# A change to a kernel

A Trainium2 kernel in raw Bass. Each change is traced through the code before it is run; then its result is given, and at the end why.

## The inputs

From the reference program:

~~~python
D_MODEL = 1024
BATCH = 1
SEQ = 256
DEPTH = 2
CHUNK = 64
N_MIXERS = 2
MLSTM_HEADS = 4
MLSTM_DK = 128
MLSTM_DV = 256
CONV_W = 4
POOL_WINDOWS = (2, 4, 8, 16)
POOL_GROUPS = 4
POOL_GW = D_MODEL // POOL_GROUPS
MEM_LEN = 256
XATTN_HEADS = 4
XATTN_HD = D_MODEL // XATTN_HEADS
D_FF = 4 * D_MODEL
N_A = (DEPTH + 1) // 2
N_B = DEPTH // 2
ALPHA = (2 * DEPTH) ** 0.25
BETA = (8 * DEPTH) ** -0.25
LN_EPS = 1e-5
DEPTH_2 = 1
N_DIFF_HEADS = 4
DIFF_HEAD_DIM = 64
DIFF_WIDTH = N_DIFF_HEADS * 2 * DIFF_HEAD_DIM
N_MLA_HEADS = 4
MLA_NOPE_DIM = 128
MLA_ROPE_DIM = 64
MLA_QK_DIM = MLA_NOPE_DIM + MLA_ROPE_DIM
MLA_V_DIM = 128
MLA_Q_RANK = 384
MLA_KV_RANK = 256
MLA_WIDTH = N_MLA_HEADS * MLA_V_DIM
MIX_WIDTH = DIFF_WIDTH + MLA_WIDTH
IN_WIDTH = 3 * DIFF_WIDTH + MLA_Q_RANK + MLA_KV_RANK + MLA_ROPE_DIM
IN_SPLITS = [DIFF_WIDTH, 2 * DIFF_WIDTH, 3 * DIFF_WIDTH,
             3 * DIFF_WIDTH + MLA_Q_RANK, 3 * DIFF_WIDTH + MLA_Q_RANK + MLA_KV_RANK]
N_MOD = 6
EPS = 1e-6
def setup_inputs(seed=0):
    out = dict(first_inputs(seed))
    for name, value in second_inputs(seed + 1).items():
        if name != "x":
            out[name + "_2"] = value
    return out
def setup_inputs(seed=0):
    import zlib
    import numpy as np
    out = dict(_drawn_inputs(seed))
    spreads = {}
    factors = {'mlstm_norm_g': 8.0,
     'pool_scale': 8.0,
     'mlp_b1': 6.071,
     'mlp_b2': 3.276,
     'lambda_q1_2': 3.104,
     'g_q_lat_2': 4.933}
    for name, (base, spread) in spreads.items():
        noise = np.random.default_rng([zlib.crc32(name.encode()), seed]).standard_normal(out[name].shape)
        drawn = base * np.exp(spread * noise) if base else spread * noise
        out[name] = __import__('jax').numpy.asarray(drawn.astype(out[name].dtype))
    for name, factor in factors.items():
        out[name] = (out[name] * factor).astype(out[name].dtype)
    return out
~~~

## The kernel

This version passes the check below. Parts that the changes do not touch are left out, as marked.

~~~python
import math
from contextlib import ExitStack
import numpy as np
import concourse.bass as bass
from concourse import mybir
F32 = mybir.dt.float32
F32R = mybir.dt.float32r
ACT = mybir.ActivationFunctionType
ALU = mybir.AluOpType
AX = mybir.AxisListType.X
ALPHA = 4 ** 0.25
LN_EPS = 1e-5
EPS = 1e-6
NEG = -1e30
NR = 4
NS = 4
CH = 2048
# ... lines 18 to 22 left out
class Count:
    known = False
    def __init__(self, sem):
        self.sem, self.at, self.n = sem, {}, 0
    def add(self, key):
        self.n += 1
        assert self.at.setdefault(key, self.n) == self.n, key
        return self.sem
# ... lines 31 to 33 left out
class Steps:
    def __init__(self, sem):
        self.sem, self.n = sem, 0
    def add(self):
        self.n += 1
        return self.sem
# ... lines 40 to 42 left out
    def then_inc(self, sem, by=1):
        return self
    def __getattr__(self, name):
        return lambda *a, **k: self
def chunk_list(I):
# ... lines 48 to 50 left out
    def add(name, src, a, b):
        out.append((name, src, a, b))
# ... lines 53 to 65 left out
    ada = [(k, c) for k in range(8) for c in range(3)]
# ... lines 67 to 117 left out
def build_program(nc, I, out):
    ctx = ExitStack()
    with ctx:
        def sb(name, shape, dt=F32):
            return ctx.enter_context(nc.sbuf_tensor(name, shape, dt))
        def sem(name):
            return ctx.enter_context(nc.semaphore(name))
        counts = []
        def count(name):
            counts.append(Count(sem(name)))
            return counts[-1]
        RAW = [sb(f"raw{i}", [128, CH]) for i in range(NR)]
        WH = [sb(f"wh{i}", [128, CH], F32R) for i in range(NS)]
        WL = [sb(f"wl{i}", [128, CH], F32R) for i in range(NS)]
        X = sb("X", [128, 2, 1024])
        U = sb("U", [128, 2, 1024])
        S = sb("S", [128, 8, 256])
        XH = sb("XH", [128, 8, 256], F32R)
        XL = sb("XL", [128, 8, 256], F32R)
# ... lines 137 to 147 left out
        YB = [ctx.enter_context(nc.psum_tensor(f"YB{i}", [128, 512], F32)) for i in range(4)]
        WB = [ctx.enter_context(nc.psum_tensor(f"WB{i}", [128, 512], F32)) for i in range(4)]
# ... lines 150 to 157 left out
        halves = lambda w: w.rearrange("p (f c) -> p f c", f=2)
# ... lines 159 to 183 left out
        PB = [TMP[:, 1024 + 512 * n:1536 + 512 * n] for n in range(2)]
# ... lines 185 to 197 left out
        PTS = [Uf[:, 1536:1920], AR[:, 5504:5888]]
# ... lines 199 to 213 left out
        LB = BV[1][:, 640:896].rearrange("p (n c) -> p n c", n=4)
        LAM = cols("lam", 4)
        JX = {"mix": [KV[:, 2048:3072], KV[:, 3072:4096]]}
        JX["ffn"] = JX["out"] = [AR[:, 0:1024], AR[:, 1024:2048]]
# ... lines 218 to 224 stand in the diff
        landed = lambda n: (s_raw[n % NR], 16 * (n // NR + 1))
        ends, freed, bank_of, bv_of = {}, {}, {}, {}
        d_idn, d_rows, d_gates, d_tab, d_mem, d_mod, d_wm, d_tb, d_lam, d_out0, d_out1 = (
            sem("in_" + n) for n in "idn rows gates tab mem mod wm tb lam out0 out1".split())
        d_x = [sem(f"in_x{t}") for t in range(2)]
        d_bv = [sem(f"in_bv{n}") for n in range(2)]
        w_hi, w_lo, w_ada, w_pool = (count(n) for n in "w_hi w_lo w_ada w_pool".split())
        pe_turn, pe_front, pe_mlstm, pe_rows, pe_xa, pe_mlp, pe_pool, pe_mod, pe_mix, pe_ffn = (
# ... lines 233 to 240 stand in the diff
        def tensor(e):
            used, holder = [0], [None] * 4
            def bank(key):
                i = used[0] % 4
# ... lines 245 to 250 left out
            def fm(m, a, b, off, o, xh=XH, xl=XL, hi=None, lo=None):
                H, L = WH[m % NS], WL[m % NS]
                at = lambda k: slice(k * b + off, k * b + off + 128)
                e.wait_ge(*w_hi[m])
                for k in range(a):
                    if hi:
                        hi(k)
                    e.matmul(o, H[:, at(k)], xh[:, k, :], start=k == 0, stop=False)
                e.wait_ge(*w_lo[m])
# ... lines 260 to 266 left out
            def tm(m, a, b, c0, c1, o, t, k0, start, stop, xh=XH, xl=XL, hi=None, lo=None, pick=None, amid=None):
                tk = slice(128 * t, 128 * t + 128)
                pick = pick or (lambda w, k: w[:, k * b + c0:k * b + c1])
                H, L = WH[m % NS], WL[m % NS]
                e.wait_ge(*w_hi[m])
                for k in range(a):
                    if hi:
                        hi(k)
                    e.matmul(o, xh[:, k0 + k, tk], pick(H, k), start=start and k == 0, stop=False)
                if amid:
                    amid()
                e.wait_ge(*w_lo[m])
                for k in range(a):
                    e.matmul(o, xh[:, k0 + k, tk], pick(L, k), start=False, stop=False)
                for k in range(a):
                    if lo:
                        lo(k)
                    f = e.matmul(o, xl[:, k0 + k, tk], pick(H, k), start=False, stop=stop and k == a - 1)
                return f
# ... lines 286 to 306 left out
            def pair(s, names, cnt, free):
# ... lines 308 to 316 left out
                def first(n, t):
                    hi = ln_hi(s, t) if n == 0 else None
# ... lines 319 to 360 left out
            for j in range(4):
                m, W = M["in", j], bank(("in", j))
                for f in range(2):
                    p = fm(m, 8, 256, 128 * f, W[:, 256 * f:256 * f + 256],
                           hi=x_hi if j == f == 0 else None, lo=x_lo if j == f == 0 else None)
# ... lines 366 to 415 left out
            def keys(j):
                m, W = M["mk", j], bank(("mk", j))
                for f in range(2):
                    p = fm(m, 8, 256, 128 * f, W[:, 256 * f:256 * f + 256],
                           hi=mt_hi if j == f == 0 else None, lo=mt_lo if j == f == 0 else None)
                p.then_inc(pe_mlstm.add(("mk", j)))
                ends[m] = pe_mlstm["mk", j]
# ... lines 423 to 499 left out
            def xattn(i, s, after):
# ... lines 501 to 518 left out
                def turned(h):
                    W = bank(("xt", i, h))
                    P = halves(PB[h % 2])
# ... lines 522 to 563 left out
            def mlp(i, s, late=None):
                def x(j):
                    return (halves(FH[j % 2]), halves(FL[j % 2]), 0, lambda t, k: e.wait_ge(*act_mlp["h", i, j]),
                            lambda t, k: e.wait_ge(*dve_mlp["h", i, j]))
                def free(t, nb):
                    return act_mlp["ct", i, nb] if t == 0 else dve_ln["u", s, t, nb]
                def up(j):
# ... lines 571 to 574 left out
                    ends[m] = pe_mlp["w1", i, j]
                def down(js):
                    rows(f"w2{i}", js[0], [("w2", i, n) for n in js], [x(n) for n in js], js[0] == 0, js[-1] == 15,
                         free if js[0] == 0 else None)
                pair(s, [("w1", i, 0), ("w1", i, 1)], pe_mlp, lambda n: dve_ln["u", s, 0, n])
# ... lines 580 to 586 left out
                if late:
                    late()
                down([14, 15])
            xattn(0, "00", "01")
            mlp(0, "01")
# ... lines 592 to 598 stand in the diff
                        e.wait_ge(*dve_ln["x", "02", t, k // 4])
                    o = ws[k // 2][:, 256 * (k % 2):256 * (k % 2) + 256]
                    if t == 0:
                        p = e.matmul(o[:, 0:128], X[:, 0, 128 * k:128 * k + 128], wm(k // 2, 0, 128),
                                     start=True, stop=True)
# ... lines 604 to 607 left out
                                     start=False, stop=True)
                    if k % 2:
                        p.then_inc(pe_pool.add((t, k // 2)))
                for g in range(4):
                    if g % 2 == 0:
# ... lines 613 to 624 stand in the diff
                for k in range(16):
                    c = 24 * n + k
                    p = e.matmul(o[:, 2 * k:2 * k + 2], MOD[:, 128 * c:128 * c + 128], ONE[:, 0:2], start=True, stop=True)
                p.then_inc(pe_mod.add(("mc", n)))
            def late():
                e.wait_ge(*w_ada[N["ada", 7, 2]])
                e.wait_ge(*dve_mod["one"])
                modulation(0, bank("mod"))
            mlp(1, "11", late)
            for n in range(2):
                for h in range(2):
                    if n == h == 1:
                        ln_turn("mix", 0, 0)
                        ln_turn("mix", 0, 1)
                    e.wait_ge(*dve_ln["u", "12", n, h])
                    src = (2048, 5120)[n] + 512 * h
                    e.matmul(YB[2 * n + h][:, :], ONE, MOD[:, src:src + 512], start=True, stop=True
# ... lines 642 to 644 left out
            def latent(name, width, Y, t, free, amid=None):
                e.wait_ge(*free)
                for kh in range(2):
                    m = M[name, kh]
                    new = name == "kl"
                    p = tm(m, 4, width, 0, width, Y[:, 0:width], t, 4 * kh, kh == 0, kh == 1,
                           hi=ln_hi("mix", t, 4 * kh) if new else None, lo=ln_lo("mix", t, 4 * kh) if new else None,
# ... lines 652 to 734 left out
            def diff_v(h):
                W, P = bank(("do", h)), PTS[h % 2]
# ... lines 737 to 762 left out
            def mla_v(h):
                W, P = bank(("mo", h)), PTS[h % 2]
# ... lines 765 to 770 left out
            def xo(b):
                if b < 2:
                    hi = lambda t, k: e.wait_ge(*act_mix["xd", b])
                    lo = lambda t, k: e.wait_ge(*dve_mix["xd", b])
                else:
                    hi = lambda t, k: e.wait_ge(*act_mix["mo", 2 * b - 4 + k])
                    lo = lambda t, k: e.wait_ge(*dve_mix["mo", 2 * b - 4 + k])
# ... lines 778 to 802 left out
            def down(js):
                def free(t, nb):
                    return dve_mix["gated", 1, nb] if t else dve_ffn["u", 0] if nb else act_ffn["g", 0]
                rows("down", js[0], [("down", n) for n in js],
                     [(halves(FH[n % 2]), halves(FL[n % 2]), 0, lambda t, k, n=n: e.wait_ge(*act_ffn["h", n]),
                       lambda t, k, n=n: e.wait_ge(*dve_ffn["h", n])) for n in js], js[0] == 0, js[-1] == 10,
# ... lines 809 to 820 left out
        def scalar(e):
            at, steps_ = [0], Steps(act_own)
            def hi_to(m):
                while at[0] < len(mms) and at[0] <= m:
                    k = at[0]
                    at[0] += 1
                    n = mms[k]
                    name, _, a, b = chunks[n]
                    raw, w = RAW[n % NR], WH[k % NS]
# ... lines 830 to 837 stand in the diff
                    else:
                        f = e.copy(w[:, 0:a * b], raw[:, 0:a * b])
                    f.then_inc(w_hi.add(k))
            def wait_own():
                e.wait_ge(*steps_.now())
            def blocks(key, q, t, n, cnt, wait, H=XH, L=XL):
                e.wait_ge(*wait)
                w = bank_of.get(key, WB[0])[:, 0:128 * n].rearrange("p (k c) -> p k c", k=n)
                e.copy(H[:, 4 * q:4 * q + n, 128 * t:128 * t + 128], w).then_inc(cnt.add(key))
            for t in range(2):
                for q in range(2):
                    blocks(("x", t, q), q, t, 4, act_front, pe_turn["x", t, q])
                if t == 0:
                    hi_to(0)
            for j in range(4):
                hi_to(M["in", j] + 3)
                W = bank_of.get(("in", j), WB[0])
                e.wait_ge(*pe_front["in", j])
                e.copy(QP[:, 2 * j:2 * j + 2, 3:259], halves(W[:, :])).then_inc(act_front.add(("qp", j)))
                freed["in", j] = act_front["qp", j]
                if j == 0:
                    W = bank_of.get("cols", WB[0])
                    e.wait_ge(*pe_front["cols"])
                    e.copy(PC[:, :], W[:, 0:278]).then_inc(act_front.add("pc"))
                    freed["cols"] = act_front["pc"]
                    e.wait_ge(d_gates, 48)
                    e.wait_ge(*dve_zero["gates"])
                    e.copy(GH[:, :, 0:4], GRAW[:, :, 0:4])
                    e.copy(GH[:, :, 32:36], GRAW[:, :, 4:8]).then_inc(act_front.add("gates"))
                if j == 2:
                    e.wait_ge(*dve_front["abs"])
                    e.activation(G[3], G[2], ACT.Exp, scale=-1.0).then_inc(steps_.add())
                    wait_own()
                    e.activation(G[4], G[3], ACT.Ln, bias=1.0).then_inc(act_front.add("ln"))
            e.wait_ge(*dve_front["bM"])
            e.activation(GT[32:36, :], G[2], ACT.Exp, scale=-1.0).then_inc(act_front.add("em"))
            e.activation(CACT, PC[:, C_C:C_C + 8], ACT.Silu).then_inc(act_front.add("cact"))
            e.wait_ge(*dve_zero["v1"])
            for j in range(4):
# ... lines 877 to 886 left out
                if j == 0 or j == 2:
                    e.wait_ge(*dve_front["conv", j // 2 * 2 + 1])
# ... lines 889 to 899 left out
            for q in range(4):
                if q == 2:
                    e.wait_ge(*dve_front["mem", 1])
                e.copy(XH[:, 2 * q:2 * q + 2, :], S[:, 2 * q:2 * q + 2, :]).then_inc(act_mlstm.add(("mt", q)))
            def keys(j):
                hi_to(M["mk", j] + 3)
                W = bank_of.get(("mk", j), WB[0])
                e.wait_ge(*pe_mlstm["mk", j])
                e.copy(KT[:, 2 * j:2 * j + 2, :], halves(W[:, :])).then_inc(act_mlstm.add(("mk", j)))
                freed["mk", j] = act_mlstm["mk", j]
            def head_a(h):
                D = DT[h % 2]
                if h == 0:
                    e.wait_ge(*dve_front["uc"])
                e.wait_ge(*dve_mlstm["d", h])
# ... lines 915 to 917 left out
            def head_c(h):
                for t in range(2):
                    Y, w = YB[(2 * h + t) % 4], cols(("hc", h, t), 4)
                    e.wait_ge(*dve_mlstm["den", h, t])
                    e.activation(JK, Y[:, 0:256], ACT.Square, scale=w[:, 1:2], accum_out=w[:, 2:3]
                                 ).then_inc(act_mlstm.add(("sq", h, t)))
            def mem_values(j):
                hi_to(M["mv", j, 1] + 3)
                for t in range(2):
                    W = bank_of.get(("mv", j, t), WB[0])
# ... lines 928 to 936 stand in the diff
            head_a(2)
            head_c(1)
            keys(3)
            head_a(3)
            head_c(2)
            def y_blocks(q):
                for t in range(2):
                    W = bank_of.get(("y", t, q), WB[0])
                    e.wait_ge(*pe_turn["y", t, q])
                    for n in range(4):
                        k = 4 * q + n
                        f = e.activation((XH[:, k] if q else YH[:, k])[:, 128 * t:128 * t + 128],
# ... lines 949 to 958 left out
            def norm(s, g, b, between):
                for t in range(2):
                    tk = slice(128 * t, 128 * t + 128)
                    for q in range(4):
# ... lines 963 to 965 left out
                        e.wait_ge(*pe_turn["ln", s, t, q])
# ... lines 967 to 972 left out
                        e.copy(XH[:, 2 * q:2 * q + 2, tk], S[:, 2 * q:2 * q + 2, tk]
                               ).then_inc(act_ln.add(("hi", s, t, q)))
                    if t == 0:
                        between()
            def ln(i, j, m):
                s = f"{i}{j}"
                for t in range(2):
                    for h in range(2):
                        W = bank_of.get(("ln", s, t, h), WB[0])
                        e.wait_ge(*pe_turn["ln", s, t, h])
                        e.copy(XH[:, 4 * h:4 * h + 4, 128 * t:128 * t + 128],
                               W[:, :].rearrange("p (k c) -> p k c", k=4)).then_inc(act_ln.add(("hi", s, t, h)))
                    if t == 0:
                        hi_to(m)
# ... lines 987 to 1043 left out
            def mlp(i, R0):
                pair_out([("w1", i, 0), ("w1", i, 1)], act_mlp, i)
                for j in range(16):
# ... lines 1047 to 1058 left out
                    if j > 1:
                        e.wait_ge(*dve_mlp["h", i, j - 2])
                    e.activation(RS, R, ACT.Square).then_inc(act_mlp.add(("s", i, j)))
                    if j > 1:
                        hi_to(M["w2", i, j - 2] + 3)
                        e.wait_ge(*ends.get(M["w2", i, j - 2], (act_own, 1)))
                    e.wait_ge(*act_mlp["s", i, j])
                    e.copy(FH[j % 2], RS).then_inc(act_mlp.add(("h", i, j)))
                hi_to(M["w2", i, 14] + 3)
            ln(0, 0, M["wout", 3] + 3)
            xattn(0)
            ln(0, 1, M["wo", 0, 3] + 3)
            mlp(0, TMP)
            for t in range(2):
                tk = slice(128 * t, 128 * t + 128)
# ... lines 1074 to 1083 stand in the diff
            def rms_half(s, t, h):
                cs = slice(512 * h, 512 * h + 512)
                e.activation(JX[s][t][:, cs], X[:, t, cs], ACT.Square, scale=1 / 32, accum_out=cols(("rms", s, t), 4)[:, h:h + 1]
                             ).then_inc(act_ln.add(("ms", s, t, h)))
            def gate_rows(n, h):
                e.wait_ge(*pe_mod["g", n, h])
                e.copy(GB[:, n, 512 * h:512 * h + 512], YB[2 * n + h][:, :]).then_inc(act_mod.add(("g", n, h)))
            def mix_half(t):
                for h in range(2):
                    e.wait_ge(*dve_ln["x", "12", t, h])
                    rms_half("mix", t, h)
            def mix_between():
                gate_rows(1, 1)
                hi_to(M["w2", 1, 15] + 4)
# ... lines 1098 to 1102 left out
            e.wait_ge(*dve_mod["mc", 0])
# ... lines 1104 to 1122 left out
            def dv(kh):
                hi_to(M["dv", kh] + 3)
                if kh == 1:
                    for t in range(2):
                        e.wait_ge(*pe_mix["dv", t])
                        e.copy(DV[:, t, :], YB[t][:, :]).then_inc(act_mix.add(("dv", t)))
# ... lines 1129 to 1242 left out
            def high(j):
                e.wait_ge(*dve_ffn["u", j])
                if j > 1:
                    e.wait_ge(*ends.get(M["down", j - 2], (act_own, 1)))
                e.copy(FH[j % 2], SU[j % 2]).then_inc(act_ffn.add(("h", j)))
            hi_to(M["gate", 0] + 3)
            e.wait_ge(*pe_ffn["pair", "gate", 0])
            e.activation(SG[0], YB[0][:, :], ACT.Silu).then_inc(act_ffn.add(("g", 0)))
# ... lines 1251 to 1254 left out
            e.copy(FH[0], W[:, :]).then_inc(act_ffn.add(("h", 0)))
# ... lines 1256 to 1264 left out
            for t in range(2):
                for h in range(2):
                    e.wait_ge(*dve_ffn["gated", t, h])
                    rms_half("out", t, h)
                cs = slice(512, 1024)
                e.wait_ge(*dve_ffn["out", t, 1])
                e.dma_start(out[0, 128 * t:128 * t + 128, cs], U[:, t, cs]).then_inc(d_out1, 16)
        def vector(e):
# ... lines 1273 to 1276 left out
            def lo_to(m):
                while at[0] < len(chunks) and at[1] <= m:
                    n = at[0]
                    at[0] += 1
                    name, _, a, b = chunks[n]
                    raw = RAW[n % NR]
                    if name[0] == "ada":
                        _, k, c = name
                        acc = MOD[:, 2048 * c:2048 * c + 2048]
                        e.wait_ge(*landed(n))
                        if k == 0 and c == 0:
                            e.wait_ge(*act_front["cact"])
                            e.wait_ge(d_mod, 16)
                        if k > 0:
# ... lines 1291 to 1296 stand in the diff
                    H, L = WH[m_ % NS], WL[m_ % NS]
                    e.wait_ge(*w_hi[m_])
                    if name[0] == "qup":
                        for (h, s), (l, _) in zip(qup_parts(H, raw), qup_parts(L, raw)):
                            f = e.tensor_tensor(l, s, h.bitcast(F32), ALU.subtract)
                    else:
                        f = e.tensor_tensor(L[:, 0:a * b], raw[:, 0:a * b], H[:, 0:a * b].bitcast(F32), ALU.subtract)
                    f.then_inc(w_lo.add(m_))
            e.memset(GH.bitcast(F32), 0.0)
            e.memset(GL.bitcast(F32), 0.0).then_inc(dve_zero.add("gates"))
            e.memset(QP[:, :, 0:3], 0.0).then_inc(dve_zero.add("qp"))
            e.memset(V1[:, :, :, 256:258], 1.0).then_inc(dve_zero.add("v1"))
            e.memset(GT[0:64, :], 0.0).then_inc(dve_zero.add("gt"))
            for t in range(2):
                for q in range(2):
                    W = bank_of.get(("x", t, q), WB[0])
                    tk = slice(128 * t, 128 * t + 128)
                    e.wait_ge(*act_front["x", t, q])
                    e.tensor_tensor(XL[:, 4 * q:4 * q + 4, tk], W[:, :].rearrange("p (k c) -> p k c", k=4),
                                    XH[:, 4 * q:4 * q + 4, tk].bitcast(F32), ALU.subtract
                                    ).then_inc(dve_front.add(("x", t, q)))
# ... lines 1318 to 1320 left out
            def conv(j):
                e.wait_ge(*act_front["qp", j])
                e.wait_ge(*dve_zero["qp"])
                if j == 0:
                    e.wait_ge(*act_front["pc"])
                for f in range(2):
# ... lines 1327 to 1334 left out
                    p.then_inc(dve_front.add(("conv", j) if f else ("conv0", j)))
            for j in range(4):
                lo_to(M["in", j] + 3)
                if j == 0:
# ... lines 1339 to 1342 left out
                    p.then_inc(dve_front.add("gates"))
# ... lines 1344 to 1366 left out
            for j in range(4):
# ... lines 1368 to 1377 left out
                if j == 2:
                    for t in range(2):
                        e.wait_ge(*pe_turn["mem", t, 1])
                        W = bank_of.get(("mem", t, 1), WB[0])
                        e.tensor_copy(S[:, 4:8, 128 * t:128 * t + 128], W[:, :].rearrange("p (k c) -> p k c", k=4)
                                      ).then_inc(dve_front.add(("mem", t)))
                        freed["mem", t, 1] = dve_front["mem", t]
            for q in range(4):
                e.wait_ge(*act_mlstm["mt", q])
                e.tensor_tensor(XL[:, 2 * q:2 * q + 2, :], S[:, 2 * q:2 * q + 2, :],
                                XH[:, 2 * q:2 * q + 2, :].bitcast(F32), ALU.subtract
                                ).then_inc(dve_mlstm.add(("mt", q)))
            def head_a(h):
# ... lines 1391 to 1396 left out
                if h > 1:
                    e.wait_ge(*dve_mlstm["sc", h - 2])
                e.scalar_tensor_tensor(D[:, 0:256], W[:, 0:256], -1.0, MSK[:, :], ALU.mult, ALU.add)
                e.scalar_tensor_tensor(D[:, 256:384], W[:, 128:256], -1.0, MSK[:, 0:128], ALU.mult, ALU.add
                                       ).then_inc(dve_mlstm.add(("d", h)))
# ... lines 1402 to 1407 left out
                e.scalar_tensor_tensor(SC[h % 2], W[:, 0:384], 128 ** -0.5, D, ALU.mult, ALU.mult
                                       ).then_inc(dve_mlstm.add(("sc", h)))
                freed["sw", h] = dve_mlstm["sc", h]
            def head_c(h):
                for t in range(2):
                    Y, w = YB[(2 * h + t) % 4], cols(("hc", h, t), 4)
# ... lines 1414 to 1417 left out
                    e.reciprocal(w[:, 1:2], w[:, 0:1]).then_inc(dve_mlstm.add(("den", h, t)))
                    e.wait_ge(*po_mlstm["r", h, t])
                    if h == t == 0:
                        e.wait_ge(*act_front["vo", 3, 1])
# ... lines 1422 to 1430 stand in the diff
            head_a(2)
            head_c(1)
            lo_to(M["mk", 3] + 3)
            head_a(3)
            head_c(2)
            lo_to(M["mv", 0, 1] + 3)
            head_c(3)
            def y_blocks(q):
                for t in range(2):
                    tk = slice(128 * t, 128 * t + 128)
                    W = bank_of.get(("y", t, q), WB[0])
                    e.wait_ge(*act_y["y", t, q])
                    for n in range(4):
                        k = 4 * q + n
                        H, L = (XH, XL) if q else (YH, YL)
                        p = e.scalar_tensor_tensor(L[:, k, tk], W[:, 128 * n:128 * n + 128],
                                                   PC[:, C_NG + k:C_NG + k + 1], H[:, k, tk].bitcast(F32),
                                                   ALU.mult, ALU.subtract)
                    p.then_inc(dve_y.add(("y", t, q)))
# ... lines 1450 to 1455 left out
            def evac(s, t, q, g, b):
                tk = slice(128 * t, 128 * t + 128)
                W = bank_of.get(("ln", s, t, q), WB[0])
                e.wait_ge(*pe_turn["ln", s, t, q])
                for n, k in enumerate((2 * q, 2 * q + 1)):
                    p = e.tensor_scalar(S[:, k, tk], W[:, 128 * n:128 * n + 128], g(k), b(k), ALU.mult, ALU.add)
                p.then_inc(dve_ln.add(("s", s, t, q)))
                freed["ln", s, t, q] = dve_ln["s", s, t, q]
                e.wait_ge(*dve_ln["s", s, t, q])
                e.tensor_copy(XH[:, 2 * q:2 * q + 2, tk], S[:, 2 * q:2 * q + 2, tk]).then_inc(dve_ln.add(("hi", s, t, q)))
            def rms_low(s, t, q):
                tk = slice(128 * t, 128 * t + 128)
                e.wait_ge(*(dve_ln if on_dve(t, q) else act_ln)["hi", s, t, q])
                e.tensor_tensor(XL[:, 2 * q:2 * q + 2, tk], S[:, 2 * q:2 * q + 2, tk],
                                XH[:, 2 * q:2 * q + 2, tk].bitcast(F32), ALU.subtract
                                ).then_inc(dve_ln.add(("lo", s, t, q)))
            def rms_turn(s, stage, z, g, b):
# ... lines 1473 to 1483 left out
                z(1, 0)
                z(1, 1)
                evac(s, 1, 1, g, b)
                evac(s, 1, 3, g, b)
# ... lines 1488 to 1495 stand in the diff
                    s, cs = self.s, slice(512 * h, 512 * h + 512)
                    e.wait_ge(*self.x_in(t, h))
                    e.wait_ge(*pe_rows[self.rows, t, h])
                    e.scalar_tensor_tensor(U[:, t, cs], X[:, t, cs], ALPHA, YB[2 * t + h][:, :], ALU.mult, ALU.add
                                           ).then_inc(dve_ln.add(("u", s, t, h)))
                    e.wait_ge(*dve_ln["u", s, t, h])
                    e.bn_stats(BN[:, t, 6 * h:6 * h + 6], U[:, t, cs]).then_inc(steps_.add())
                    if h == 1:
                        e.wait_ge(*steps_.now())
                        step(e.bn_aggr(BN[:, t, 12:14], BN[:, t, 0:12]))
                        e.tensor_scalar(BN[:, t, 13:14], BN[:, t, 13:14], LN_EPS, None, ALU.add
                                        ).then_inc(dve_ln.add(("var", s, t)))
                def centre(self, t, h):
                    s, cs = self.s, slice(512 * h, 512 * h + 512)
                    e.wait_ge(*self.g_in)
                    e.scalar_tensor_tensor(U[:, t, cs], U[:, t, cs], BN[:, t, 12:13], BV[self.g][:, cs],
                                           ALU.subtract, ALU.mult).then_inc(dve_ln.add(("c", s, t, h)))
                def scale(self, t, h):
                    s, cs = self.s, slice(512 * h, 512 * h + 512)
# ... lines 1515 to 1520 stand in the diff
                    s = self.s
                    W, at_ = bank_of.get(("ln", s, t, h), WB[0]), (slice(None), slice(4 * h, 4 * h + 4),
                                                                  slice(128 * t, 128 * t + 128))
                    e.wait_ge(*act_ln["hi", s, t, h])
                    e.tensor_tensor(XL[at_], W[:, :].rearrange("p (k c) -> p k c", k=4), XH[at_].bitcast(F32),
                                    ALU.subtract).then_inc(dve_ln.add(("lo", s, t, h)))
                    freed["ln", s, t, h] = dve_ln["lo", s, t, h]
# ... lines 1528 to 1548 left out
            def xattn(i):
                def q(h):
                    lo_to(M["wq", i, h] + 3)
                def scores(h):
# ... lines 1553 to 1555 left out
                    e.tensor_scalar(w[:, 0:2], w[:, 0:2], -1 / 16, None, ALU.mult).then_inc(dve_xa.add(("max", i, h)))
                    e.wait_ge(*act_xa["e", i, h])
                    step(e.reciprocal(w[:, 4:6], w[:, 2:4]))
                    for t in range(2):
                        P = PB[h % 2][:, 256 * t:256 * t + 256]
                        p = e.tensor_scalar(P, P, w[:, 4 + t:5 + t], None, ALU.mult)
                    p.then_inc(dve_xa.add(("p", i, h)))
                def values(h):
                    W = bank_of.get(("xv", i, h), WB[0])
                    e.wait_ge(*act_xa["o", i, h])
                    e.tensor_tensor(XL[:, 2 * h:2 * h + 2, :], halves(W[:, :]),
                                    XH[:, 2 * h:2 * h + 2, :].bitcast(F32), ALU.subtract
                                    ).then_inc(dve_xa.add(("o", i, h)))
# ... lines 1569 to 1583 left out
            def mlp(i, R0, late=None):
                for n in range(2):
                    lo_to(M["w1", i, n] + 3)
                for j in range(16):
# ... lines 1588 to 1593 left out
                    e.tensor_tensor(FL[j % 2], RS, FH[j % 2].bitcast(F32), ALU.subtract
                                    ).then_inc(dve_mlp.add(("h", i, j)))
                    if 4 <= j < 8:
                        n, b_in = bv_of.get(("b2", i), (0, (d_bv[0], 16)))
                        t, h = divmod(j - 4, 2)
                        cs = slice(512 * h, 512 * h + 512)
                        e.wait_ge(*b_in)
                        e.scalar_tensor_tensor(X[:, t, cs], BV[n][:, cs], 1 / ALPHA, X[:, t, cs], ALU.mult, ALU.add
                                               ).then_inc(dve_mlp.add(("b2", i, t, h)))
                if late:
                    late()
                lo_to(M["w2", i, 14] + 3)
            layer_norm(0, 0, "wout", lambda t, h: (d_x[t], 16))
            lo_to(M["wout", 3] + 3)
            xattn(0)
# ... lines 1609 to 1640 stand in the diff
            e.wait_ge(*pe_xa["v", 1, 3])
            e.memset(ONE, 1.0).then_inc(dve_mod.add("one"))
            def modulation_out(n, o):
                a, g = 16 * n, (C_GM, C_GF)[n]
                e.wait_ge(*pe_mod["mc", n])
                e.tensor_copy(MC[:, a:a + 16], o[:, 0:32].rearrange("p (n a) -> p n a", a=2)[:, :, 0]
                              ).then_inc(dve_mod.add(("mcc", n)))
                e.wait_ge(*dve_mod["mcc", n])
                e.scalar_tensor_tensor(MC[:, a + 8:a + 16], MC[:, a + 8:a + 16], 1.0, PC[:, g:g + 8],
                                       ALU.add, ALU.mult).then_inc(dve_mod.add(("mc", n)))
            def late():
                modulation_out(0, bank_of.get("mod", WB[0]))
                freed["mod"] = dve_mod["mcc", 0]
            mlp(1, KV, late)
            n12 = Norm(1, 2, "w21", lambda t, h: dve_mlp["b2", 1, t, h])
            def rms_z(s, t, h):
                cs = slice(512 * h, 512 * h + 512)
                e.wait_ge(*po_ln["r", s, t])
                e.tensor_scalar(U[:, t, cs], X[:, t, cs], cols(("rms", s, t), 4)[:, 3:4], None, ALU.mult
                                ).then_inc(dve_ln.add(("z", s, t, h)))
# ... lines 1661 to 1696 left out
            def latents(_):
                for name, n, H, L, c in (("lk", 2, LKH, LKL, C_GK), ("lq", 3, LQH, LQL, C_GQ)):
                    for t in range(2):
                        W, tk = bank_of.get((name, t), WB[0]), slice(128 * t, 128 * t + 128)
# ... lines 1701 to 1748 left out
            def diff_s(h):
# ... lines 1750 to 1760 left out
                w2 = w[:, 0:8].rearrange("p (m c) -> p m c", m=2)[:, :, 2:4]
# ... lines 1762 to 1859 left out
        def gpsimd(e):
# ... lines 1861 to 1921 left out
            f.then_inc(w_pool.add("scaled"))
# ... lines 1923 to 1935 left out
            e.wait_ge(*po_ln["r", "mix", 1])
# ... lines 1937 to 1939 left out
            e.memset(KPE[0:64, 1, :], 0.0).then_inc(po_mix.add("zero"))
            e.wait_ge(*po_mix["zero"])
# ... lines 1942 to 1952 left out
            rms_stats("ffn")
            users[:] = [dve_ln["z", "ffn", 1, 1]] * 2
            bvec("final", I["g_final_2"])
            rms_stats("out")
        def sync(e):
            def load(n):
# ... lines 1959 to 1965 stand in the diff
                e.dma_start(dst, src).then_inc(s_raw[n % NR], 16)
            vec = lambda v: v.rearrange("(k c) -> k c", c=128)
            mat = lambda v: v.rearrange("i (k c) -> (i k) c", c=128)
            lnr = lambda v: v.rearrange("i j (k c) -> (i j k) c", c=128)
# ... lines 1970 to 1986 left out
            for n in range(2, len(chunks)):
                if n == N["kl", 0] + 8:
                    e.wait_ge(*pe_mod["mc", 1])
                    e.wait_ge(*dve_ln["x", "12", 1, 1])
# ... lines 1991 to 1996 left out
            for t in range(2):
                e.wait_ge(*dve_ffn["out", t, 0])
# ... lines 1999 to 2058 left out
~~~

## The check

Each version is built for the chip and then run in the instruction-level simulator with its race detector on. The run must end, and the outputs must be finite and agree with the reference within bounds. A version can fail by a data race, a semaphore race, a deadlock, NaN or inf, wrong values, a read of memory that it has not written, or a refusal by the build. The simulator fills memory that was never written with NaN and refuses most reads of bytes that still belong to an earlier tile.

## Change 1, to the kernel above

~~~diff
--- before.py
+++ after.py
@@ -218,7 +218,7 @@
         SG = [AR[:, 1024 * n:1024 * n + 512] for n in range(2)]
         SU = [AR[:, 1024 * n + 512:1024 * n + 1024] for n in range(2)]
         chunks = chunk_list(I)
-        mms = [n for n, c in enumerate(chunks) if c[0][0] != "ada"]
+        mms = [n for n, c in enumerate(chunks) if c[0][0] not in ("ada", "pool")]
         N = {c[0]: n for n, c in enumerate(chunks)}
         M = {chunks[n][0]: m for m, n in enumerate(mms)}
         s_raw = [sem(f"raw_in{i}") for i in range(NR)]
@@ -233,8 +233,8 @@
             count("pe_" + n) for n in "turn front mlstm rows xa mlp pool mod mix ffn".split())
         act_front, act_mlstm, act_y, act_ln, act_xa, act_mlp, act_pool, act_mod, act_mix, act_ffn = (
             count("act_" + n) for n in "front mlstm y ln xa mlp pool mod mix ffn".split())
-        dve_zero, dve_front, dve_mlstm, dve_y, dve_ln, dve_xa, dve_mlp, dve_pool, dve_mod, dve_mix, dve_ffn = (
-            count("dve_" + n) for n in "zero front mlstm y ln xa mlp pool mod mix ffn".split())
+        dve_zero, dve_front, dve_mlstm, dve_y, dve_ln, dve_xa, dve_mlp, dve_mod, dve_mix, dve_ffn = (
+            count("dve_" + n) for n in "zero front mlstm y ln xa mlp mod mix ffn".split())
         po_front, po_mlstm, po_ln, po_mod, po_mix = (
             count("po_" + n) for n in "front mlstm ln mod mix".split())
         act_own, dve_own, po_own = (sem(n + "_own") for n in ("act", "dve", "po"))
@@ -592,7 +592,7 @@
             wm = lambda g, a, c: WM[:, 272 * g + a:272 * g + c]
             ws = [bank(("pool", n)) for n in range(4)]
             e.wait_ge(d_wm, 16)
-            m = M["pool",]
+            P = RAW[N["pool",] % NR]
             for t in range(2):
                 for k in range(8):
                     if k % 4 == 0:
@@ -613,12 +613,15 @@
                         e.wait_ge(*dve_ln["u", "02", t, g // 2])
                     if t == 1 and g == 3:
                         ln_turn("10", 0, 0)
-                    p = tm(m, 2, 256, 512 * g, 512 * g + 256, YB[2 * t + g // 2][:, 256 * (g % 2):256 * (g % 2) + 256],
-                           t, 2 * g, True, True, hi=lambda k: e.wait_ge(*act_pool[t, g]),
-                           lo=lambda k: e.wait_ge(*dve_pool[t, g]))
+                    if t == g == 0:
+                        e.wait_ge(*w_pool["scaled"])
+                    e.wait_ge(*act_pool[t, g])
+                    for k in range(2):
+                        p = e.matmul(YB[2 * t + g // 2][:, 256 * (g % 2):256 * (g % 2) + 256],
+                                     S[:, 2 * g + k, 128 * t:128 * t + 128],
+                                     P[:, 512 * g + 256 * k:512 * g + 256 * k + 256], start=k == 0, stop=k == 1)
                     if g % 2:
                         p.then_inc(pe_rows.add(("pool", t, g // 2)))
-            ends[m] = pe_rows["pool", 1, 1]
             ln_turn("10", 0, 1)
             xattn(1, "10", "11")
             def modulation(n, o):
@@ -830,8 +833,6 @@
                     e.wait_ge(*landed(n))
                     if k >= NS:
                         e.wait_ge(*ends.get(k - NS, (act_own, 1)))
-                    if name == ("pool",):
-                        e.wait_ge(*w_pool["scaled"])
                     if name[0] == "qup":
                         for o, s in qup_parts(w, raw):
                             f = e.copy(o, s)
@@ -928,9 +929,9 @@
                     e.wait_ge(*pe_mlstm["mv", j, t])
                     e.copy(VM[:, t, 512 * j:512 * j + 512], W[:, :]).then_inc(act_mlstm.add(("mv", j, t)))
                     freed["mv", j, t] = act_mlstm["mv", j, t]
-            keys(0)
             head_a(0)
             head_a(1)
+            keys(0)
             keys(1)
             head_c(0)
             keys(2)
@@ -1074,10 +1075,9 @@
                 for g in range(4):
                     e.wait_ge(*pe_pool[t, g])
                     W = bank_of.get(("pool", g), WB[0])
-                    e.copy(XH[:, 2 * g:2 * g + 2, tk], halves(W[:, :])[:, :, tk]).then_inc(act_pool.add((t, g)))
-                if t == 0:
-                    hi_to(M["pool",] + 2)
-            ln(1, 0, M["pool",] + 3)
+                    e.copy(S[:, 2 * g:2 * g + 2, tk], halves(W[:, :])[:, :, tk]).then_inc(act_pool.add((t, g)))
+                    freed["pool", g] = act_pool[t, g]
+            ln(1, 0, M["w2", 0, 15] + 3)
             xattn(1)
             ln(1, 1, M["wo", 1, 3] + 3)
             mlp(1, KV)
@@ -1291,6 +1291,8 @@
                             e.wait_ge(*w_ada[N["ada", k - 1, c]])
                         e.scalar_tensor_tensor(acc, raw[:, :], CACT[:, k:k + 1], acc, ALU.mult, ALU.add
                                                ).then_inc(w_ada.add(n))
+                        continue
+                    if name == ("pool",):
                         continue
                     m_ = at[1]
                     at[1] += 1
@@ -1422,9 +1424,9 @@
                     e.scalar_tensor_tensor(U[:, t, 256 * h:256 * h + 256], Y[:, 0:256], w[:, 3:4],
                                            OG[:, t, 256 * h:256 * h + 256], ALU.mult, ALU.mult
                                            ).then_inc(dve_y.add(("u", h, t)))
-            lo_to(M["mk", 0] + 3)
             head_a(0)
             head_a(1)
+            lo_to(M["mk", 0] + 3)
             lo_to(M["mk", 1] + 3)
             head_c(0)
             lo_to(M["mk", 2] + 3)
@@ -1488,8 +1490,8 @@
                 for q in range(4):
                     rms_low(s, 1, q)
             class Norm:
-                def __init__(self, i, j, rows, x_in):
-                    self.s, self.rows, self.x_in = f"{i}{j}", rows, x_in
+                def __init__(self, i, j, rows, x_in, x_read=None):
+                    self.s, self.rows, self.x_in, self.x_read = f"{i}{j}", rows, x_in, x_read
                     self.g, self.g_in = bv_of.get(("g", self.s), (0, (d_bv[0], 16)))
                     self.b, self.b_in = bv_of.get(("b", self.s), (1, (d_bv[1], 16)))
                 def head(self, t, h):
@@ -1515,6 +1517,8 @@
                     e.wait_ge(*self.b_in)
                     e.wait_ge(*po_ln["r", s, t])
                     e.wait_ge(*dve_ln["c", s, t, h])
+                    if self.x_read:
+                        e.wait_ge(*self.x_read(h))
                     e.scalar_tensor_tensor(X[:, t, cs], U[:, t, cs], BN[:, t, 14:15], BV[self.b][:, cs],
                                            ALU.mult, ALU.add).then_inc(dve_ln.add(("x", s, t, h)))
                 def low(self, t, h):
@@ -1609,32 +1613,21 @@
             layer_norm(0, 1, "wo0", lambda t, h: dve_ln["x", "00", t, h])
             lo_to(M["wo", 0, 3] + 3)
             mlp(0, TMP)
-            def pool_lows(t):
-                tk = slice(128 * t, 128 * t + 128)
-                for g in range(4):
-                    W = bank_of.get(("pool", g), WB[0])
-                    e.wait_ge(*act_pool[t, g])
-                    e.tensor_tensor(XL[:, 2 * g:2 * g + 2, tk], halves(W[:, :])[:, :, tk],
-                                    XH[:, 2 * g:2 * g + 2, tk].bitcast(F32), ALU.subtract).then_inc(dve_pool.add((t, g)))
-                    freed["pool", g] = dve_pool[t, g]
             n02 = Norm(0, 2, "w20", lambda t, h: dve_mlp["b2", 0, t, h])
             n02.head(0, 0)
             n02.head(0, 1)
             n02.first()
             n02.head(1, 0)
             n02.head(1, 1)
-            pool_lows(0)
             for h in range(2):
                 n02.centre(1, h)
                 n02.scale(1, h)
-            n10 = Norm(1, 0, "pool", lambda t, h: dve_ln["x", "02", t, h])
+            n10 = Norm(1, 0, "pool", lambda t, h: dve_ln["x", "02", t, h], lambda h: pe_pool[1, 2 * h + 1])
             n10.head(0, 0)
-            pool_lows(1)
             n10.head(0, 1)
             n10.first()
-            lo_to(M["pool",] + 2)
             n10.second()
-            lo_to(M["pool",] + 3)
+            lo_to(M["w2", 0, 15] + 3)
             xattn(1)
             layer_norm(1, 1, "wo1", lambda t, h: dve_ln["x", "10", t, h])
             lo_to(M["wo", 1, 3] + 3)
@@ -1959,7 +1952,8 @@
                 _, src, a, b = chunks[n]
                 if n >= NR:
                     before = chunks[n - NR][0]
-                    e.wait_ge(*(w_ada[n - NR] if before[0] == "ada" else w_lo[M[before]]))
+                    e.wait_ge(*(w_ada[n - NR] if before[0] == "ada" else
+                                pe_rows["pool", 1, 1] if before[0] == "pool" else w_lo[M[before]]))
                 dst = RAW[n % NR][:, 0:a * b]
                 if len(src.shape) == 3:
                     dst = dst.rearrange("p (a b) -> p a b", a=a)
~~~

### Trace

1. Hunks in order.
- 218: "pool" leaves `mms`; `M["pool",]` is gone and later m drop by one.
- 233: `dve_pool` removed.
- 592: `P = RAW[N["pool",] % NR]`.
- 613: `tm` replaced by two fp32 matmuls per g, from S and P into YB; waits on `w_pool["scaled"]` and `act_pool[t, g]`; `ends[m]` removed.
- 830: the `w_pool` wait leaves `hi_to`.
- 928, 1422: `keys(0)` and `lo_to(M["mk", 0] + 3)` move behind `head_a(1)`.
- 1074: the scalar copy writes S, not XH; `freed["pool", g]` becomes `act_pool`; `hi_to` bound becomes `M["w2", 0, 15] + 3`.
- 1291: `lo_to` skips pool.
- 1488, 1515: `x_read` wait in `Norm.scale`.
- 1609: `pool_lows` removed; `n10` gets `x_read`; new `lo_to` bound.
- 1959: the load four chunks after pool waits on `pe_rows["pool", 1, 1]`.

2. Operands of the new matmul. S and RAW are both F32 in SBUF; lhsT is [128,128], rhs [128,256], out 256 fp32 columns at 0 or 256 of one bank. g=0: P columns 0:256, 256:512; g=3, k=1: 1792:2048 = CH. Old `pick` gave `k*256 + 512*g`, the same columns; the old `xh[:, 2g+k, tk]` index matches `S[:, 2*g+k, tk]`. Flags: g=0 opens and closes its group, then g=1's start clears the bank's bits. The Trainium skill, PSUM — Partial Sum Buffer, states that the flag clears bits, not data, so g=0's finished sum stays. Precision is full fp32. Values unchanged.

3. Is P landed and scaled? The PE waits `w_pool["scaled"]` at t=g=0, before any read of P. The old `hi_to` waited on it before copying `raw`, so the scaling is in place in raw. Gpsimd's own wait for the landing is in the lines left out.

4. Reuse of P's slot. Let n = N["pool",]. Load n+4 waits `pe_rows["pool", 1, 1]`, attached to the t=1, g=3, k=1 matmul. The Trainium skill, TensorE: Matmul & The Clock Gate, states matmuls finish in program order, so all reads of P are complete. No overwrite race.

5. Does that later release close a cycle? The PE code before `pe_rows["pool",1,1]` needs `act_pool[*]`, `dve_ln["u","02",..]`, `dve_ln["x","02",..]` and, through `ln_turn("10",0,0)`, scale of n10 for t=0. Any `hi_to` or `lo_to` before these that reached raw chunk n+4 would hang. With p the old `M["pool",]`, `hi_to(M["pool",] + 2)` following mlp 0 places pool right after w2,0,15, so `M["w2",0,15]` = p-1. The last prefetch in `mlp(0)` is `M["w2",0,14] + 3` = p+1 on both engines. Old p+1 was the first mm chunk after pool; new p+1 is the second, raw n+2 without ada chunks between. `lo_to` stops once `at[1]` passes m, so it reads nothing further. The new bound p+2 is the third chunk after pool, raw n+3, the same chunk as old `M["pool",] + 3`. On scalar it comes after `ln`'s t=0 waits on `pe_turn["ln","10",0,1]`, which the PE issues after the pool loop; on vector after `n10.second()`. So only chunks up to new p+1 matter. Two ada chunks between pool and that chunk would push it to n+4; the placement in `chunk_list` is left out. `dve_mod["one"]` follows `pe_xa["v", 1, 3]` and `late` waits on ada 7,2 in mlp 1, so ada chunks are spread somewhere before; nothing printed puts them here.

6. WH/WL slots. `hi_to` for new k=p+1 waits `ends[p-3]`, w2,0,13, already issued by the PE in `down`; k=p+2 waits `ends[p-2]`. `ends[m]` for pool has no user left because pool holds no slot. Slots come from M on all engines, so the shift is consistent.

7. Writes of S by the scalar copy. Earlier readers: `e.copy(XH.., S..)` on scalar and `tensor_tensor(XL.., S..)` with `dve_mlstm["mt", q]`, which the PE awaited through `mt_lo` long before `pe_pool`. The copy waits `pe_pool[t, g]`, so it follows them. t=0 writes columns 0:128 and t=1 columns 128:256 of each k, disjoint from the PE's reads of the other half. Every `S[:, 2g+k, tk]` is written before `act_pool[t, g]` fires. A later writer, `evac` in "mix", waits on `pe_turn`, far behind the pool matmuls. Any alias of S within lines 137 to 213 is not printed.

8. PSUM banks ws[g]. t=0 matmuls write, scalar reads after `pe_pool[0,g]`. The t=1 matmuls rewrite the same bank: the PE has passed `act_pool[0,g]` for all four g in the t=0 inner loop. Vector no longer reads these banks. `freed["pool", g]` ends as `act_pool[1,g]`; `ln_turn("10",0,0)` at t=1, g=3 takes the slot after four `bank` calls, that of pool 0, freed by `act_pool[1,0]`, already met. The next takes pool 1. The YB waits on `dve_ln["u","02",t,g//2]` stay.

9. Waits lost with `pool_lows`: vector's waits on `act_pool[t,g]`. `pool_lows(1)` ordered `n10.first()`, whose scale overwrites `X[:, 0, cs]`, after the PE's t=1 matmuls, which accumulate (`start=False`) and can read X[:,0]. The new `x_read(h)` = `pe_pool[1, 2h+1]`: h=0 covers k=0..3, columns 0:512; h=1 covers k up to 7. Keys (1,1) and (1,3) exist, since `k % 2` adds `(t, k//2)`. Cycle test: `pe_pool[1,*]` needs `dve_ln["x","02",1,*]`, issued by `n02.scale(1,h)` before `n10`. No cycle. `n02.scale(1,h)` writes X[:,1], which the t=0 matmul does not read (`X[:, 0, ...]`), so losing `pool_lows(0)` costs nothing there. `n10.head(0,h)` reads YB[h] after `pe_rows["pool",0,h]`; g=2,3 write YB[1], a separate bank from YB[0].

10. XH/XL. The pool no longer writes them. The next writes, `ln` "10" hi and `low`, follow `pe_turn["ln","10",..]`, after the earlier PE readers. `low` waits `act_ln["hi"]`.

11. The `keys(0)` move. Scalar: `head_a(0)`, `head_a(1)` wait on `dve_mlstm["d",h]`; vector's `head_a` now runs before its `lo_to(mk0+3)`. A cycle needs the PE to wait on `freed["mk",0]` or on hi/lo of mk0 before producing what the two heads need. The PE's order, lines 423 to 499, is left out and unchanged. If it issues keys(0) first, mk0's hi and lo must come from an earlier prefetch; the `+3` pattern of the `hi_to` and `lo_to` calls just before supplies that. The bank of mk0 is reused four `bank` calls later; if two heads take four or more banks before their results, the PE waits on scalar's copy, which now sits behind `head_a(1)`. With bank calls mk0, then two per head, the fourth after mk0 would be head 1's second; scalar's `head_a(1)` as printed waits only on vector's "d", computed from the first. The remaining lines 915 to 917 are not printed. KT's write moves later, and PE readers wait on `act_mlstm["mv", 1, 1]`, a later copy on scalar. `Count` keys are resolved by name, so reordering keeps values right.

12. Weighing. No printed line gives a certain fault. Open risks: a hang from step 5 or step 11, both resting on unprinted lines. The riskiest new access is the overwrite of X[:,0] in `n10` scale against the PE's t=1 reads, closed by `e.wait_ge(*self.x_read(h))`; next the reload of P, closed by the `pe_rows["pool", 1, 1]` wait. The version is expected to pass.

Verdict before the run: it passes the check (chance of passing: 66 in 100).

### Result

The version passed the check. It also gave the right result on a Trainium2 chip.

## Why change 1 passed

A near version failed with a data race:

~~~text
RaceCondition: Single-core race (core 0)
WRITE(X) without proper synchronization with prior op READ(X) which is PE instruction #2423, but this WRITE is only synchronized with PE instructions through #2421.
Prior Instruction I-6660 :  PE Matmult out=[dt.float32@WB3_set+128:[[512, 128], [1, 16]]] in=[dt.float32@AR_set+7808:[[8800, 128], [1, 16]], dt.float32@X_set:[[2048, 128], [1, 128]]] start_tensor_calc=False stop_tensor_calc=True tile_size=(128, 128) tile_position=(0, 0) 
[cut]
~~~

From that version to this one:

~~~diff
--- before.py
+++ after.py
@@ -1491,6 +1491,6 @@
                     rms_low(s, 1, q)
             class Norm:
-                def __init__(self, i, j, rows, x_in):
-                    self.s, self.rows, self.x_in = f"{i}{j}", rows, x_in
+                def __init__(self, i, j, rows, x_in, x_read=None):
+                    self.s, self.rows, self.x_in, self.x_read = f"{i}{j}", rows, x_in, x_read
                     self.g, self.g_in = bv_of.get(("g", self.s), (0, (d_bv[0], 16)))
                     self.b, self.b_in = bv_of.get(("b", self.s), (1, (d_bv[1], 16)))
@@ -1518,4 +1518,6 @@
                     e.wait_ge(*po_ln["r", s, t])
                     e.wait_ge(*dve_ln["c", s, t, h])
+                    if self.x_read:
+                        e.wait_ge(*self.x_read(h))
                     e.scalar_tensor_tensor(X[:, t, cs], U[:, t, cs], BN[:, t, 14:15], BV[self.b][:, cs],
                                            ALU.mult, ALU.add).then_inc(dve_ln.add(("x", s, t, h)))
@@ -1621,5 +1623,5 @@
                 n02.centre(1, h)
                 n02.scale(1, h)
-            n10 = Norm(1, 0, "pool", lambda t, h: dve_ln["x", "02", t, h])
+            n10 = Norm(1, 0, "pool", lambda t, h: dve_ln["x", "02", t, h], lambda h: pe_pool[1, 2 * h + 1])
             n10.head(0, 0)
             n10.head(0, 1)
~~~

The weakest place is `Norm.scale` of `n10`, which overwrites `X[:, t, cs]` while the PE's t=1 pool matmuls still read `X[:, 0]`. The rule comes from the Trainium skill, Trainium Architecture — The Big Picture: engines are ordered only through semaphores.

In the earlier kernel, `pool_lows(1)` stood before `n10.first()` and waited on `act_pool[1, g]`, which follows `pe_pool[1, g]`. The change removes that block and adds `e.wait_ge(*self.x_read(h))` with `pe_pool[1, 2 * h + 1]`. That count is raised on the last matmul of k=3 for h=0 and of k=7 for h=1, matching columns 0:512 and 512:1024. Matmuls finish in program order (step 4), so the earlier k are covered.

The near version lacks this wait. Its message names I-6660, PE instruction #2423: it reads 128 columns of X at offset 0, which is `X[:, 0, 0:128]`, with `start_tensor_calc=False`, and writes 16 columns at `WB3_set+128`. That fits k=0 of t=1. The write was ordered only through #2421, likely the end of the t=0 pool rows reached by `pe_rows`. The writer is cut from the message; it is likely the scale for t=0, h=0. The near version on a chip: not run.

The reload of P's slot is held by `pe_rows["pool", 1, 1]`.

The trace in hindsight. The forecast was right. Step 9 decided it: it listed the waits lost with `pool_lows(1)` and closed them with `x_read`. Its "can read X[:,0]" was inferred, since the t=1 operands are left out; the near version's message confirms that read. Step 2's "Values unchanged" is too strong: `tm` summed three hi/lo products and left out the product of the two low parts, so the new fp32 matmuls need agree with it only within the bounds of the check.

Several steps rested on left-out lines or a guess: step 3 (gpsimd's landing wait), steps 5 and 6 (chunk order around pool and w2,0,13 to w2,0,15), step 7 (aliases of S), step 8 (which bank `ln_turn` takes), step 11 (PE order, "two per head"). The run ended with right values and no reported race, which settles the hang doubts of steps 5 and 11 for the simulator; the chip run also finished correctly.

To carry over. When a block is removed from an engine's stream in raw Bass, list each of its waits and what later writes on that engine they ordered through a chain of semaphores. Each such write to bytes that an earlier instruction may still be using, and that no remaining wait, drain or barrier covers, needs new ordering, for example a wait on the increment of the last instruction that reads those bytes.
